# A change to a kernel

A Trainium2 kernel in raw Bass. Each change is traced through the code before it is run; then its result is given, and at the end why.

## The inputs

From the reference program:

~~~python
D_MODEL = 1024
BATCH = 1
SEQ = 1024
DEPTH = 2
DEC_BATCH = 8
DEC_SEQ = 8
PAST_LEN = 8192
PAGE_SIZE = 128
HEAD_DIM = 64
A_WIDTH = D_MODEL // 4
B_WIDTH = D_MODEL // 2
C_WIDTH = D_MODEL - A_WIDTH - B_WIDTH
A_HEADS = A_WIDTH // HEAD_DIM
B_HEADS = B_WIDTH // HEAD_DIM
B_KV_HEADS = B_HEADS // 2
C_HEADS = C_WIDTH // HEAD_DIM
MIX_WIDTH = A_WIDTH + B_WIDTH + C_WIDTH
IDX_HEADS = 8
IDX_DIM = 64
TOPK_MAX = 256
Q_BLOCK = 128
ROT_DIM = HEAD_DIM // 4
ROPE_THETA = 500000.0
MLSTM_CHUNK = 64
DECAY_LORA = 64
AAA_LORA = 64
GATE_LORA = 128
RWKV_LN_EPS = 64e-5
NORM_EPS = 1e-6
D_FF = ((8 * D_MODEL + 767) // 768) * 256
A_SPLITS = (A_WIDTH, A_WIDTH, A_WIDTH, A_WIDTH, 2 * A_HEADS)
B_SPLITS = (B_WIDTH, B_KV_HEADS * HEAD_DIM, B_KV_HEADS * HEAD_DIM,
            IDX_HEADS * IDX_DIM, IDX_DIM, IDX_HEADS)
C_SPLITS = (C_WIDTH, C_WIDTH, C_WIDTH, DECAY_LORA, AAA_LORA, GATE_LORA)
A_PROJ = sum(A_SPLITS)
B_PROJ = sum(B_SPLITS)
C_PROJ = sum(C_SPLITS)
~~~

The reference program's inputs, by name, type and shape:

~~~text
x_prompt: float32 [1, 1024, 1024]
x_sample: float32 [8, 8, 1024]
cache_k: float32 [2, 640, 128, 4, 64]
cache_v: float32 [2, 640, 128, 4, 64]
cache_idx_k: float32 [2, 640, 128, 64]
state_mlstm_C: float32 [2, 8, 4, 64, 64]
state_mlstm_n: float32 [2, 8, 4, 64]
state_mlstm_m: float32 [2, 8, 4]
state_rwkv_shift: float32 [2, 8, 1024]
state_rwkv_S: float32 [2, 8, 4, 64, 64]
page_table: int32 [8, 64]
norm_mix: float32 [2, 1024]
w_in: float32 [2, 1024, 3664]
mlstm_gate_b: float32 [2, 8]
mlstm_norm: float32 [2, 256]
rwkv_mu: float32 [2, 1024]
rwkv_w0: float32 [2, 256]
rwkv_w2: float32 [2, 64, 256]
rwkv_a0: float32 [2, 256]
rwkv_a2: float32 [2, 64, 256]
rwkv_g2: float32 [2, 128, 256]
rwkv_k_k: float32 [2, 256]
rwkv_k_a: float32 [2, 256]
rwkv_r_k: float32 [2, 4, 64]
rwkv_ln_w: float32 [2, 256]
rwkv_ln_b: float32 [2, 256]
w_out: float32 [2, 1024, 1024]
norm_ffn: float32 [2, 1024]
w_gate: float32 [2, 1024, 2816]
w_up: float32 [2, 1024, 2816]
w_down: float32 [2, 2816, 1024]
norm_final: float32 [1024]
~~~

## The kernel

This version passes the check below. Parts that the changes do not touch are left out, as marked.

~~~python
from contextlib import ExitStack
import math
import numpy as np
import concourse.bass as bass
from concourse import mybir
F32 = mybir.dt.float32
U32 = mybir.dt.uint32
I32 = mybir.dt.int32
ALU = mybir.AluOpType
ACT = mybir.ActivationFunctionType
AX = mybir.AxisListType.X
P = 128
D = 1024
KT = D // P
SEQ = 1024
# ... lines 16 to 19 left out
NT = SEQ // P
TILES = NT + 1
ROWS = TILES * P
# ... lines 23 to 36 left out
DFF = 2816
FT = DFF // P
# ... lines 39 to 53 left out
class Stage:
# ... lines 55 to 57 left out
        self.ctx = ExitStack()
        self.sems = []
        return self
    def sb(self, name, shape, dt=F32):
        return self.ctx.enter_context(self.nc.sbuf_tensor(name, shape, dt, allow_name_mangling=True))
    def ps(self, name, shape):
        return self.ctx.enter_context(self.nc.psum_tensor(name, shape, F32, allow_name_mangling=True))
    def sem(self, name):
        s = self.nc.alloc_semaphore(name=f"{name}_{self.nc.next_id()}")
        self.sems.append(s)
        return s
    def close_sems(self):
        self.nc.all_engine_barrier()
        self.nc.clear_and_free_semaphores(self.sems)
        self.nc.all_engine_barrier()
        self.sems = []
# ... lines 74 to 77 left out
class Chain:
    def __init__(self, eng, sem, base=0):
        self.eng, self.sem, self.base, self.n = eng, sem, base, 0
    def __call__(self, ins):
        self.n += 1
        ins.then_inc(self.sem, 1)
        self.eng.wait_ge(self.sem, self.base + self.n)
def rows_at(ap, r0, n=P):
    return ap[bass.ds(r0, n), :]
def layer(ap, l):
    names = " ".join(f"a{i}" for i in range(len(ap.shape) - 1))
    return ap[bass.ds(l, 1)].rearrange(f"o {names} -> (o a0) {names[3:]}") if len(ap.shape) > 2 else ap[bass.ds(l, 1), :]
def all_rows(ap, n=P):
    return ap.partition_broadcast(n)
PROJ_CHUNKS = [(0, 512), (512, 512), (1024, 8), (B0, 512), (BK0, 512), (BIQ0, 512), (BIK0, 72),
               (C0, 512), (C0 + 512, 512)]
def stage_project(nc, l, io, sc, const):
    with Stage(nc) as st:
        w = st.sb("w_in", [P, KT, P_IN])
        g = st.sb("g_mix", [P, D])
        x = st.sb("x_tile", [P, D])
        sq = st.sb("sq", [P, D])
        xT = st.sb("xT", [P, KT, P])
        pr = st.sb("proj", [P, P_IN])
        stat = st.sb("stat", [P, 4])
# ... lines 103 to 107 left out
        pt = [st.ps(f"pt{i}", [P, 4, P]) for i in range(3)]
        w_loaded = st.sem("w_loaded")
        with nc.Block() as block:
            @block.sync
            def _(sp):
                for k in range(KT):
                    sp.dma_start(w[:, k, :], layer(io["w_in"], l)[k * P:(k + 1) * P, :]).then_inc(w_loaded, 16)
                sp.dma_start(g[:, :], all_rows(layer(io["norm_mix"], l)[0, :])).then_inc(w_loaded, 16)
                sp.wait_ge(w_loaded, 16 * (KT + 1))
        st.close_sems()
        with nc.Fori(0, TILES) as i:
            x_loaded = st.sem("x_loaded")
            sumsq = st.sem("sumsq")
            root = st.sem("root")
            normed = st.sem("normed")
# ... lines 123 to 126 left out
            chain_s = st.sem("dve_chain")
# ... lines 128 to 130 left out
            stored = st.sem("stored")
            with nc.Block() as block:
# ... lines 133 to 155 left out
                def _(act):
                    act.wait_ge(x_loaded, 32)
                    act.activation(sq[:, :], x[:, :], ACT.Square, accum_out=stat[:, 0:1]).then_inc(sumsq, 1)
                    act.wait_ge(sumsq, 1)
                    act.activation(stat[:, 1:2], stat[:, 0:1], ACT.Sqrt, bias=const["eps"][:, 0:1], scale=1.0 / D).then_inc(root, 1)
                    for n, (c0, cw) in enumerate(PROJ_CHUNKS):
                        act.wait_ge(chunk_done, n + 1)
                        act.activation(pr[:, c0:c0 + cw], pp[n % 4][:, 0:cw], ACT.Copy).then_inc(chunk_out, 1)
# ... lines 164 to 197 left out
                def _(pe):
                    ident = const["ident"][:, :]
# ... lines 200 to 240 left out
def stage_mlstm(nc, l, io, sc, const):
    H1 = HD + 1
    def group(seqs, W, tiles, row0, tag):
        G, L = seqs, W // seqs
        with Stage(nc) as st:
# ... lines 246 to 290 left out
            ident = const["ident"]
            loaded = st.sem("loaded")
# ... lines 293 to 335 left out
            def body(i):
                S_ = st.sem
# ... lines 338 to 341 left out
                kw_r, st_p, chain_s, ms_r, rt_r, og_e, y_r, stored = S_("kw_ready"), S_("state_psum"), S_("dve_chain"), S_("ms"), S_("root"), S_("og_exp"), S_("y_ready"), S_("stored")
# ... lines 343 to 345 left out
                    def _(sp):
                        rr = i * P + row0
                        sp.dma_start(a[:, :], rows_at(sc["pa"], rr)).then_inc(a_loaded, 16)
                        sp.wait_ge(y_r, 1)
                        sp.dma_start(sc["y"][bass.ds(rr, W), 0:AW], og[0:W, 1, :]).then_inc(stored, 16)
                        sp.wait_ge(stored, 16)
# ... lines 352 to 515 left out
            stored = st.sem("stored")
# ... lines 517 to 529 left out
                def _(dve):
                    for bb in range(G):
                        dve.wait_ge(turned, bb + 1)
                        dve.tensor_copy(nat[:, bb, :, :].rearrange("p h k -> p (h k)"), pC[bb % 2][0:HD, 0:2 * P]).then_inc(copied, 1)
                    dve.wait_ge(turned, G + 1)
                    dve.tensor_copy(nn[:, :].rearrange("p (a k) -> p a k", k=HD), pq[0:G, 0:4, 0:HD]).then_inc(copied, 1)
                @block.sync
                def _(sp):
                    sp.wait_ge(copied, G + 1)
                    for bb in range(G):
                        sp.dma_start(layer(io[tag + "_mlstm_C"], l)[bb].rearrange("h v k -> v h k"), nat[:, bb]).then_inc(stored, 16)
                    sp.dma_start(layer(io[tag + "_mlstm_n"], l).rearrange("b h k -> b (h k)"), nn[:, :]).then_inc(stored, 16)
                    with nc.allow_non_contiguous_dma(reason="a few state words"):
                        sp.dma_start(layer(io[tag + "_mlstm_m"], l).rearrange("b h -> h b"), mp[:, :]).then_inc(stored, 16)
                    sp.wait_ge(stored, 16 * (G + 2))
    group(1, P, NT, 0, "p")
    group(DB, NS, 1, SEQ, "s")
def stage_rwkv(nc, l, io, sc, const):
    def group(seqs, W, tiles, row0, tag):
# ... lines 549 to 554 left out
        with Stage(nc) as st:
# ... lines 556 to 597 left out
            ident = const["ident"]
# ... lines 599 to 605 left out
            loaded = st.sem("loaded")
# ... lines 607 to 645 left out
            def body(i):
                S_ = st.sem
                x_loaded, shifted, lora_in, lora_p, lora_T, lora_o, g_out = (S_(n) for n in ("x_loaded", "shifted", "lora_in", "lora_T_psum", "lora_T", "lora_out", "g_out"))
# ... lines 649 to 652 left out
                var_r, std_r, y_r, stored, chain_s, msk_r = (S_(n) for n in ("var", "std", "y_ready", "stored", "dve_chain", "masked"))
                with nc.Block() as block:
                    @block.sync
                    def _(sp):
                        rr = i * P + row0
                        sp.dma_start(x[:, :], rows_at(sc["pc"], rr)).then_inc(x_loaded, 16)
                        sp.dma_start(pv[:, :], rows_at(sc["prev"], rr)).then_inc(x_loaded, 16)
                        sp.wait_ge(y_r, 1)
                        sp.dma_start(sc["y"][bass.ds(rr, W), AW + BW:D], yq[0:W, :, :].rearrange("p h d -> p (h d)")).then_inc(stored, 16)
                        sp.wait_ge(stored, 16)
# ... lines 663 to 897 left out
            stored = st.sem("stored")
            with nc.Block() as block:
                @block.tensor
                def _(pe):
                    for bb in range(NG):
                        if bb >= 2:
                            pe.wait_ge(copied, bb - 1)
                        for k in range(CH):
                            ins = pe.transpose(bk[bb % 2][0:HD, k * HD:(k + 1) * HD], ST[:, k, bb, :], ident[0:HD, 0:HD])
                        ins.then_inc(turned, 1)
                @block.vector
                def _(dve):
                    for bb in range(NG):
                        dve.wait_ge(turned, bb + 1)
                        dve.tensor_copy(nat[:, bb, :, :], hv(bk[bb % 2], HD)).then_inc(copied, 1)
                @block.sync
                def _(sp):
                    sp.wait_ge(copied, NG)
                    for bb in range(NG):
                        sp.dma_start(layer(io[tag + "_rwkv_S"], l)[bb].rearrange("h v k -> v h k"), nat[:, bb]).then_inc(stored, 16)
                    sp.wait_ge(stored, 16 * NG)
    group(1, P, NT, 0, "p")
    group(DB, NS, 1, SEQ, "s")
def stage_prompt_dsa(nc, l, io, sc, const):
    STRUCK = -3e38
    with Stage(nc) as st:
# ... lines 924 to 938 left out
        ps = [st.ps(f"ps{b}", [P, 2, 512]) for b in range(2)]
        pt = st.ps("pt", [P, 2, 4, P])
        po = [st.ps(f"po{b}", [P, 512]) for b in range(2)]
        ident = const["ident"]
        loaded = st.sem("loaded")
        with nc.Block() as block:
            @block.sync
            def _(sp):
                sp.dma_start(kT[:, :, :], sc["kT"][:, :, 0:SEQ].rearrange("a p n -> p a n")).then_inc(loaded, 16)
                sp.dma_start(ikT[:, :], sc["ikT"][:, 0:SEQ]).then_inc(loaded, 16)
                sp.dma_start(v[:, :, :], sc["v"][0:SEQ, :].rearrange("(t p) n -> p t n", p=P)).then_inc(loaded, 16)
                sp.wait_ge(loaded, 48)
        st.close_sems()
        def tile(i):
# ... lines 953 to 956 left out
            s_p, s_r, mx_r, p_r, pt_p, pt_a, pt_d, o_p, o_r, stored, chain_s = (st.sem(n) for n in (
                "s_psum", "s_ready", "max_ready", "p_ready", "pT_psum", "pT_act", "pT_dve", "o_psum", "o_ready", "stored", "dve_chain"))
            with nc.Block() as block:
                @block.sync
                def _(sp):
                    c = slice(i * P, (i + 1) * P)
                    sp.dma_start(iqT[:, :, :], sc["iqT"][:, :, c].rearrange("a p n -> p a n")).then_inc(q_loaded, 16)
                    sp.dma_start(iw[:, 0, :], sc["iw"][c, :]).then_inc(q_loaded, 16)
                    sp.dma_start(qT[:, :, :], sc["qT"][:, :, c].rearrange("a p n -> p a n")).then_inc(q_loaded, 16)
                    sp.wait_ge(o_r, BH)
                    sp.dma_start(sc["y"][c, AW:AW + BW], o[:, :, :].rearrange("p h d -> p (h d)")).then_inc(stored, 16)
                    sp.wait_ge(stored, 16)
# ... lines 969 to 1009 left out
                def _(act):
                    for h in range(IH):
# ... lines 1012 to 1014 left out
                        act.activation(rl[h % 2][:, 0:N], ps[h % 2][:, :, :].rearrange("p a n -> p (a n)")[:, 0:N], ACT.Relu, scale=HD ** -0.5).then_inc(idx_r, 1)
                    for h in range(BH):
# ... lines 1017 to 1019 left out
                        act.activation(pr[h % 2][:, 0:N], s[h % 2][:, 0:N], ACT.Exp, bias=mx[:, 1, h:h + 1], scale=HD ** -0.5,
                                       accum_out=mx[:, 2, h:h + 1]).then_inc(p_r, 1)
# ... lines 1022 to 1025 left out
                        act.activation(pT[h % 2][:, 0:m, :], pt[:, 0, 0:m, :], ACT.Copy).then_inc(pt_a, 1)
                @block.vector
                def _(dve):
# ... lines 1029 to 1059 left out
                    for h in range(BH):
                        if h + 1 < BH:
                            mask_and_max(h + 1)
                        if nch > 1:
# ... lines 1064 to 1066 left out
                            dve.tensor_copy(pT[h % 2][:, 4:i + 1, :], pt[:, 1, 0:i - 3, :]).then_inc(pt_d, 1)
# ... lines 1068 to 1071 left out
            st.close_sems()
# ... lines 1073 to 1079 left out
def stage_sample_index(nc, l, io, sc, const):
    table = io["cache_idx_k"].rearrange("l n (c o) d -> (l n c) (o d)", o=OFFS)
    with Stage(nc) as st:
# ... lines 1083 to 1092 left out
        pt = [st.ps(f"pt{b}", [P, 4, P]) for b in range(2)]
        pi = [st.ps(f"pi{b}", [P, 512]) for b in range(2)]
        pw = [st.ps(f"pw{b}", [DT, 2, 512]) for b in range(2)]
        ident = const["ident"]
        zeroed = st.sem("zeroed")
        chain_s = st.sem("dve_chain")
        loaded = st.sem("loaded")
        pages = st.sb("pages", [P, 2 * DB], I32)
        with nc.Block() as block:
            @block.sync
            def _(sp):
                sp.dma_start(pages[:, :], io["pages"]).then_inc(loaded, 16)
                sp.dma_start(ikn[:, :], sc["ikT"][0:HD, SEQ:SEQ + NS]).then_inc(loaded, 16)
                sp.wait_ge(loaded, 32)
            @block.vector
            def _(dve):
                chain = Chain(dve, chain_s)
                dve.memset(iq[:, :, :, :], 0.0)
                dve.wait_ge(loaded, 32)
# ... lines 1112 to 1117 left out
        st.close_sems()
        with nc.Fori(0, DB) as b:
            (idx_r, got0, got1, got2, got3, q_loaded, pk_r, kt_p, kt_r, i_p, i_r, w_p, w_r, n_p, n_r, nw_p, nw_r, stored, chain_s) = (st.sem(n) for n in (
# ... lines 1121 to 1123 left out
            with nc.Block() as block:
                @block.gpsimd
                def _(pool):
                    pool.wait_ge(idx_r, 1)
                    for n in range(4):
                        pool.indirect_dma_start(ik[n][:, :], None, table, bass.IndirectOffsetOnAxis(ap=idx[:, n:n + 1], axis=0)).then_inc(got[n], 16)
                @block.sync
                def _(sp):
# ... lines 1132 to 1142 left out
                    for f in range(2):
                        sp.dma_start(sc["score"][bass.ds(b * DT + f * NS, DT), :], rows[:, f, :]).then_inc(stored, 16)
                    sp.dma_start(sc["score_new"][bass.ds(b * DT, DT), :], rown[:, :]).then_inc(stored, 16)
# ... lines 1146 to 1196 left out
                def _(dve):
                    chain = Chain(dve, chain_s)
                    dve.tensor_copy(idx[:, :], const["runs"][:, bass.ds(b * 2, 2), :].rearrange("p f j -> p (f j)")).then_inc(idx_r, 1)
# ... lines 1200 to 1204 left out
                    def copy_kt(m):
# ... lines 1206 to 1208 left out
                        dve.tensor_copy(kt[m % 2][:, :, :], pt[m % 2][:, :, :]).then_inc(kt_r, 1)
# ... lines 1210 to 1223 left out
            st.close_sems()
def stage_sample_select(nc, l, io, sc, const):
    with Stage(nc) as st:
# ... lines 1227 to 1238 left out
        loaded, cand_r, moved, merged, spread, sel_r, stored, chain_s, new_r = (st.sem(n) for n in (
            "loaded", "cand_ready", "moved", "merged", "spread", "sel_ready", "stored", "dve_chain", "new_ready"))
        with nc.Block() as block:
            @block.sync
            def _(sp):
                for q in range(4):
                    sp.dma_start(s[:, q * 1024:(q + 1) * 1024], sc["score"][:, q * 1024:(q + 1) * 1024]).then_inc(loaded, 16)
                sp.dma_start(cm[:, 2 * TOPK:], sc["score_new"]).then_inc(loaded, 16)
# ... lines 1247 to 1259 left out
            def _(dve):
                chain = Chain(dve, chain_s)
                dve.memset(ones[:, :], 1.0)
                dve.wait_ge(loaded, 80)
# ... lines 1264 to 1293 left out
def stage_sample_attend(nc, l, io, sc, const):
# ... lines 1295 to 1307 left out
    with Stage(nc) as st:
# ... lines 1309 to 1325 left out
        pt = [st.ps(f"pt{b}", [P, 4, P]) for b in range(2)]
# ... lines 1327 to 1330 left out
        ident = const["ident"]
        loaded = st.sem("loaded")
# ... lines 1333 to 1337 left out
        with nc.Block() as block:
            @block.sync
            def _(sp):
                sp.dma_start(rows, sc["bias"]).then_inc(b_loaded, 16)
                sp.dma_start(S[1][0:NS, 0, :], sc["bias_new"]).then_inc(b_loaded, 16)
                sp.dma_start(kn[:, :, :], sc["kT"][:, :, SEQ:SEQ + NS].rearrange("a p n -> p a n")).then_inc(loaded, 16)
                sp.dma_start(qs[:, :, :], sc["qT"][:, :, SEQ:SEQ + NS].rearrange("a p n -> p a n")).then_inc(loaded, 16)
                sp.dma_start(vn[:, :], sc["v"][SEQ:SEQ + NS, :]).then_inc(loaded, 16)
                sp.wait_ge(loaded, 48)
            @block.tensor
            def _(pe):
# ... lines 1349 to 1355 left out
                pe.transpose(pn[0:NS, 0:NS], S[1][0:NS, 0, :], ident[0:NS, 0:NS]).then_inc(b_p, 1)
# ... lines 1357 to 1367 left out
        st.close_sems()
        with nc.Fori(0, DB - U + 1, U) as b:
            (idx_r, q_r, kt_p, kt_d, kt_c, s_p, s_r, sn_r, n_p, mx_r, mxT_p, dg_r, nm_p, sub_r, e_r, den_r, den_p, den_u, v_u, o_p, y_r, chain_s) = (st.sem(n) for n in (
# ... lines 1371 to 1374 left out
            def arrived(eng, g):
                eng.wait_ge(got[g % RING], 16 * (g // RING + 1))
            with nc.Block() as block:
                @block.gpsimd
                def _(pool):
                    pool.wait_ge(idx_r, 1)
                    for g, (kind, u, n) in enumerate(gathers):
# ... lines 1382 to 1387 left out
                        pool.indirect_dma_start(ring[g % RING][:, :], None, tk if kind == "k" else tv,
                                                bass.IndirectOffsetOnAxis(ap=idx[:, u, n:n + 1], axis=0)).then_inc(got[g % RING], 16)
                @block.sync
                def _(sp):
                    for u in range(U):
                        c = bass.ds((b + u) * DT + SEQ, DT)
# ... lines 1394 to 1399 left out
                def _(pe):
                    qd = lambda u, a: q[u % 2][:, a, :, :, :].rearrange("p e g t -> p (e g t)")
                    def turn(u, m):
# ... lines 1403 to 1408 left out
                        for k in range(4):
                            r = (m % 8 * 2) * KW + k * P
                            ins = pe.transpose(pt[M % 2][:, k, :], ring[g % RING][:, r:r + P], ident[:, :])
# ... lines 1412 to 1427 left out
                    def turn_max(u):
# ... lines 1429 to 1431 left out
                        pe.transpose(px[0:NR, 128:256], mx[:, :], ident[:, :]).then_inc(mxT_p, 1)
# ... lines 1433 to 1464 left out
                def _(act):
# ... lines 1466 to 1468 left out
                    for u in range(U):
                        for m in range(1, STEPS, 2):
# ... lines 1471 to 1474 left out
                            act.activation(kt[1][:, :, :], pt[1][:, :, :], ACT.Copy).then_inc(kt_c, 1)
# ... lines 1476 to 1479 left out
                def _(dve):
                    chain = Chain(dve, chain_s)
                    rt = lambda ap: ap.rearrange("p (r t) -> p r t", t=DT)
                    def place_scores(u, k):
                        bank = STEPS // 4 * u + k
                        dve.wait_ge(s_p, 4 * (bank + 1))
                        dve.tensor_tensor(S[u % 2][:, 8 * k:8 * k + 8, :].rearrange("p n (r t) -> p n r t", t=DT),
                                          pS[bank % 2][:, :, :].rearrange("p n (r t) -> p n r t", t=DT),
                                          bT[:, 8 * k:8 * k + 8, bass.ds((b + u) * DT, DT)].unsqueeze(2).to_broadcast([P, 8, BH, DT]), ALU.add).then_inc(s_r, 1)
# ... lines 1489 to 1492 left out
                    def row_max(u):
# ... lines 1494 to 1496 left out
                        dve.tensor_scalar(dg[:, :], ident[0:NR, 0:NR], mr[:, 1:2], None, ALU.mult).then_inc(dg_r, 1)
# ... lines 1498 to 1506 left out
                    def finish(u):
                        dve.wait_ge(den_p, u + 1)
                        dve.reciprocal(mr[:, 2:3], px[0:NR, 400:401]).then_inc(den_u, 1)
# ... lines 1510 to 1516 left out
                    for u in range(U):
                        ins = dve.tensor_copy(idx[:, u, :], const["runs"][:, bass.ds((b + u) * 2, 2), :].rearrange("p f j -> p (f j)"))
                    ins.then_inc(idx_r, 1)
                    for u in range(U):
                        if u >= 2:
                            dve.wait_ge(s_p, STEPS * (u - 1))
                        for e in range(2):
                            r = slice(HD * e, HD * e + HD)
                            for a in range(2):
                                ins = dve.tensor_copy(q[u % 2][r, a, e, :, :], qs[r, 2 * a:2 * a + 2, bass.ds((b + u) * DT, DT)])
# ... lines 1527 to 1531 left out
                        dve.tensor_tensor(rt(S[u % 2][0:NS, NTL - 1, :]), rt(pn[0:NS, 0:NR]),
                                          bnT[:, bass.ds((b + u) * DT, DT)].unsqueeze(1).to_broadcast([NS, BH, DT]), ALU.add).then_inc(sn_r, 1)
                        for m in range(0, STEPS, 2):
# ... lines 1535 to 1538 left out
                            dve.tensor_copy(kt[0][:, :, :], pt[0][:, :, :]).then_inc(kt_d, 1)
# ... lines 1540 to 1545 left out
                            if u and m == 10:
                                subtract(u - 1)
                            if u and m == 18:
                                add_up(u - 1)
                        place_scores(u, STEPS // 4 - 1)
                        if u:
                            finish(u - 1)
                    take_max(U - 1)
                    row_max(U - 1)
                    subtract(U - 1)
# ... lines 1556 to 1660 stand in the diff
        sg = [st.sb(f"sig{b}", [P, 512]) for b in range(2)]
# ... lines 1662 to 1668 stand in the diff
        stored = [st.sem(f"stored{b}") for b in range(2)]
        with nc.Block() as block:
            @block.sync
            def _(sp):
                def load(b, f):
                    for k, which in enumerate(("w_gate", "w_up")):
                        sp.dma_start(wb[b][:, k, :, :], layer(io[which], l)[:, bass.ds(f * P, P)].rearrange("(k p) n -> p k n", p=P)).then_inc(w_loaded[b], 16)
# ... lines 1676 to 1685 stand in the diff
                        load(b, f + 2 + b)
                for b in range(2):
                    store(b, FT - 2)
                for b in range(2):
# ... lines 1690 to 1697 stand in the diff
                        for n, (c0, cw) in enumerate(FF_COLS):
                            pe.wait_ge(used, NC * f + NC * b + n + 1)
                            for which, bank, done in ((0, pg[n], gate_done), (1, pu[n], up_done)):
                                for k in range(KT):
                                    ins = pe.matmul(bank[:, 0:cw], wb[b][:, which, k, :], nT[:, k, c0:c0 + cw], start=(k == 0), stop=(k == KT - 1))
                                ins.then_inc(done, 1)
            @block.scalar
            def _(act):
                with act.Fori(0, FT - 1, 2) as f:
                    for m in range(2 * NC):
                        c0, cw = FF_COLS[m % NC]
                        act.wait_ge(gate_done, NC * f + m + 1)
                        act.wait_ge(used, NC * f + m + 2)
                        act.activation(e[m % 2][:, 0:cw], pg[m % NC][:, 0:cw], ACT.Exp, scale=-1.0).then_inc(exped, 1)
                        act.activation(gate[m % 2][:, 0:cw], pg[m % NC][:, 0:cw], ACT.Copy).then_inc(gate_out, 1)
            @block.vector
            def _(dve):
                dve.memset(sg[0][:, 0:1], 0.0).then_inc(used, NC)
                with dve.Fori(0, FT - 1, 2) as f:
                    chain = Chain(dve, chain_s, 9 * f)
                    for m in range(2 * NC):
                        c0, cw = FF_COLS[m % NC]
                        dve.wait_ge(exped, NC * f + m + 1)
                        chain(dve.tensor_scalar(sg[m % 2][:, 0:cw], e[m % 2][:, 0:cw], 1.0, None, ALU.add))
                        chain(dve.reciprocal(e[m % 2][:, 0:cw], sg[m % 2][:, 0:cw]))
                        dve.wait_ge(gate_out, NC * f + m + 1)
                        chain(dve.tensor_tensor(sg[m % 2][:, 0:cw], gate[m % 2][:, 0:cw], e[m % 2][:, 0:cw], ALU.mult))
                        dve.wait_ge(up_done, NC * f + m + 1)
# ... lines 1726 to 1784 stand in the diff
        g = st.sb("g_final", [P, D])
        sq = st.sb("sq", [P, D])
        stat = st.sb("stat", [P, 4])
        def body(i, rows, out):
            x_loaded = st.sem("x_loaded")
            sumsq = st.sem("sumsq")
            root = st.sem("root")
            chain_s = st.sem("dve_chain")
            normed = st.sem("normed")
            stored = st.sem("stored")
            with nc.Block() as block:
                @block.sync
                def _(sp):
                    sp.dma_start(x[:, :], rows_at(sc["x"], i * P)).then_inc(x_loaded, 16)
                    sp.dma_start(g[:, :], all_rows(io["norm_final"])).then_inc(x_loaded, 16)
                    sp.wait_ge(normed, 1)
                    sp.dma_start(out, sq[0:rows, :]).then_inc(stored, 16)
                    sp.wait_ge(stored, 16)
                @block.scalar
                def _(act):
                    act.wait_ge(x_loaded, 32)
                    act.activation(sq[:, :], x[:, :], ACT.Square, accum_out=stat[:, 0:1]).then_inc(sumsq, 1)
                    act.wait_ge(sumsq, 1)
                    act.activation(stat[:, 1:2], stat[:, 0:1], ACT.Sqrt, bias=const["eps"][:, 0:1], scale=1.0 / D).then_inc(root, 1)
                @block.vector
                def _(dve):
                    chain = Chain(dve, chain_s)
                    dve.wait_ge(root, 1)
                    chain(dve.reciprocal(stat[:, 2:3], stat[:, 1:2]))
                    dve.scalar_tensor_tensor(out=sq[:, :], in0=x[:, :], scalar=stat[:, 2:3], in1=g[:, :],
                                             op0=ALU.mult, op1=ALU.mult).then_inc(normed, 1)
            st.close_sems()
        with nc.Fori(0, NT) as i:
            body(i, P, rows_at(io["y_prompt"].rearrange("b t n -> (b t) n"), i * P))
        body(NT, NS, io["y_sample"].rearrange("b t n -> (b t) n"))
INPUTS = ['x_prompt', 'x_sample', 'cache_k', 'cache_v', 'cache_idx_k', 'state_mlstm_C', 'state_mlstm_n',
          'state_mlstm_m', 'state_rwkv_shift', 'state_rwkv_S', 'page_table', 'norm_mix', 'w_in', 'mlstm_gate_b',
          'mlstm_norm', 'rwkv_mu', 'rwkv_w0', 'rwkv_w2', 'rwkv_a0', 'rwkv_a2', 'rwkv_g2', 'rwkv_k_k', 'rwkv_k_a',
          'rwkv_r_k', 'rwkv_ln_w', 'rwkv_ln_b', 'w_out', 'norm_ffn', 'w_gate', 'w_up', 'w_down', 'norm_final']
OUTPUTS = [('y_prompt', (1, SEQ, D)), ('y_sample', (DB, DT, D))]
# ... lines 1825 to 1829 left out
def stage_start(nc, io, sc, const):
    with Stage(nc) as st:
# ... lines 1832 to 1834 left out
        with nc.Block() as block:
            @block.vector
            def _(dve):
                dve.memset(const["zeros"][:, :], 0.0).then_inc(made, 1)
                dve.memset(const["eps"][:, :], EPS).then_inc(filled, 1)
                dve.memset(const["ones"][:, :], 1.0).then_inc(filled, 1)
                dve.memset(const["lneps"][:, :], LN_EPS).then_inc(filled, 1)
                dve.memset(const["lbase"][:, :], 0.0).then_inc(filled, 1)
            @block.sync
            def _(sp):
                sp.dma_start(sc["x"][0:SEQ, :], io["x_prompt"].rearrange("b t n -> (b t) n")).then_inc(laid, 16)
                sp.dma_start(sc["x"][SEQ:SEQ + NS, :], io["x_sample"].rearrange("b t n -> (b t) n")).then_inc(laid, 16)
                sp.dma_start(const["ident"][:, :], io["ident"]).then_inc(laid, 16)
# ... lines 1848 to 1850 left out
                sp.dma_start(sc["x"][SEQ + NS:ROWS, :], const["zeros"][0:P - NS, 0:D]).then_inc(laid, 16)
                sp.dma_start(sc["y"][SEQ + NS:ROWS, :], const["zeros"][0:P - NS, 0:D]).then_inc(laid, 16)
                sp.wait_ge(laid, 112)
def build(nc, io):
    sc = {}
    for name, shape in (("x", (ROWS, D)), ("pa", (ROWS, A_PROJ)), ("v", (ROWS, KVH * HD)), ("iw", (ROWS, IH)),
                        ("pc", (ROWS, C_PROJ)), ("prev", (ROWS + 1, C_PROJ)), ("k", (ROWS, KVH * HD)),
                        ("ik", (ROWS, HD)), ("qT", (4, P, ROWS)), ("iqT", (4, P, ROWS)), ("kT", (2, P, ROWS)),
                        ("ikT", (P, ROWS)), ("y", (ROWS, D)),
                        ("nT", (P, KT, ROWS)), ("hT", (FT, P, ROWS)),
                        ("score", (P, HALF)), ("score_new", (NS, NS)), ("bias", (P, HALF)), ("bias_new", (NS, NS))):
        sc[name] = nc.dram_tensor("scratch_" + name, shape, F32).ap()
    with ExitStack() as ctx:
        const = {}
        for name, shape in (("ident", [P, P]), ("zeros", [P, D]), ("eps", [P, 1]), ("ones", [P, P]), ("lneps", [P, 1]),
                            ("masks", [P, NMASK, P])):
            const[name] = ctx.enter_context(nc.sbuf_tensor("c_" + name, shape, F32))
        const["lbase"] = ctx.enter_context(nc.sbuf_tensor("c_lbase", [P, 1], F32))
        const["sub"] = ctx.enter_context(nc.sbuf_tensor("c_sub", [P, 2], F32))
        const["runs"] = ctx.enter_context(nc.sbuf_tensor("c_runs", [P, 2 * DB, 2], U32))
        stage_start(nc, io, sc, const)
        with nc.Fori(0, DEPTH) as l:
            stage_project(nc, l, io, sc, const)
            stage_mlstm(nc, l, io, sc, const)
            stage_rwkv(nc, l, io, sc, const)
            stage_prompt_dsa(nc, l, io, sc, const)
# ... lines 1877 to 1885 stand in the diff
    inv = (500000.0 ** (-np.arange(half, dtype=np.float32) / half)).astype(np.float32)
    pos = np.concatenate([np.arange(SEQ), PAST + np.arange(NS) % DT, np.zeros(P - NS)]).astype(np.float32)
    ang = (pos[:, None] * inv[None, :]).astype(np.float32)
    return np.concatenate([np.cos(ang), np.sin(ang)], axis=1).astype(np.float32)
def mask_tables():
    s = np.arange(P)[:, None]
    t = np.arange(P)[None, :]
    out = []
    out.append(np.where(s <= t, 0.0, NEG))
# ... lines 1895 to 1923 left out
def kernel(**inputs):
# ... lines 1925 to 1927 left out
    arrays, io = {}, {}
    host = {name: np.ascontiguousarray(inputs[name]) for name in INPUTS}
    host["rope"] = rope_table()
    host["ident"] = np.eye(P, dtype=np.float32)
# ... lines 1932 to 1937 left out
        io[name] = nc.dram_tensor("in_" + name, a.shape, mybir.dt.from_np(a.dtype), kind="ExternalInput").ap()
    for name, shape in OUTPUTS:
        io[name] = nc.dram_tensor("out_" + name, shape, F32, kind="ExternalOutput").ap()
# ... lines 1941 to 1943 left out
~~~

## The check

Each version is built for the chip and then run in the instruction-level simulator with its race detector on. The run must end, and the outputs must be finite and agree with the reference within bounds. A version can fail by a data race, a semaphore race, a deadlock, NaN or inf, wrong values, a read of memory that it has not written, or a refusal by the build. The simulator fills memory that was never written with NaN and refuses most reads of bytes that still belong to an earlier tile.

## Change 1, to the kernel above

~~~diff
--- before.py
+++ after.py
@@ -1556,105 +1556,146 @@
                     add_up(U - 1)
                     finish(U - 1)
             st.close_sems()
-def stage_mix_out(nc, l, io, sc, const):
+def nth_load(t, par):
+    return 8 * t + (8 if par else 16)
+def stage_mix_out(nc, l, io, sc, const, nT):
     with Stage(nc) as st:
         w = st.sb("w_out", [P, KT, D])
         g = st.sb("g_ffn", [P, D])
-        x = st.sb("x_tile", [P, D])
-        y = st.sb("y_tile", [P, D])
+        x = [st.sb(f"x_tile{b}", [P, D]) for b in range(2)]
+        y = [st.sb(f"y_tile{b}", [P, D]) for b in range(2)]
         xn = st.sb("xn", [P, D])
         sq = st.sb("sq", [P, D])
-        yT = st.sb("yT", [P, KT, P])
-        nT = st.sb("nT", [P, KT, P])
+        yT = [st.sb(f"yT{b}", [P, KT, P]) for b in range(2)]
         stat = st.sb("stat", [P, 4])
-        pm = [st.ps(f"pm{i}", [P, 512]) for i in range(2)]
+        pm = [[st.ps(f"pm{b}{i}", [P, 512]) for i in range(2)] for b in range(2)]
         pt = [st.ps(f"pt{i}", [P, 4, P]) for i in range(4)]
-        w_loaded = st.sem("w_loaded")
+        w_loaded, g_loaded, yT_psum, yT_ready, mixed, x_new, sumsq, root, chain_s, normed, nT_psum, nT_ready = (st.sem(n) for n in (
+            "w_loaded", "g_loaded", "yT_psum", "yT_ready", "mixed", "x_new", "sumsq", "root", "dve_chain", "normed", "nT_psum", "nT_ready"))
+        y_loaded, x_loaded, stored = ([st.sem(f"{n}{b}") for b in range(2)] for n in ("y_loaded", "x_loaded", "stored"))
+        def tiles(eng, step, tail):
+            step(0, 0, behind=False)
+            with eng.Fori(1, TILES - 3, 2) as i:
+                step(i, 1)
+                step(i + 1, 0)
+            step(TILES - 2, 1)
+            step(TILES - 1, 0, ahead=False)
+            tail(TILES)
         with nc.Block() as block:
             @block.sync
             def _(sp):
-                for k in range(KT):
-                    sp.dma_start(w[:, k, :], layer(io["w_out"], l)[k * P:(k + 1) * P, :]).then_inc(w_loaded, 16)
-                sp.dma_start(g[:, :], all_rows(layer(io["norm_ffn"], l)[0, :])).then_inc(w_loaded, 16)
-                sp.wait_ge(w_loaded, 16 * (KT + 1))
-        st.close_sems()
-        with nc.Fori(0, TILES) as i:
-            y_loaded = st.sem("y_loaded")
-            x_loaded = st.sem("x_loaded")
-            yT_psum = st.sem("yT_psum")
-            yT_ready = st.sem("yT_ready")
-            mixed = st.sem("mixed")
-            x_new = st.sem("x_new")
-            sumsq = st.sem("sumsq")
-            root = st.sem("root")
-            chain_s = st.sem("dve_chain")
-            normed = st.sem("normed")
-            nT_psum = st.sem("nT_psum")
-            nT_ready = st.sem("nT_ready")
-            stored = st.sem("stored")
-            with nc.Block() as block:
-                @block.sync
-                def _(sp):
-                    r = i * P
-                    sp.dma_start(y[:, :], rows_at(sc["y"], r)).then_inc(y_loaded, 16)
-                    sp.dma_start(x[:, :], rows_at(sc["x"], r)).then_inc(x_loaded, 16)
-                    sp.wait_ge(x_new, 2)
-                    sp.dma_start(rows_at(sc["x"], r), x[:, :]).then_inc(stored, 16)
-                    sp.wait_ge(nT_ready, 2)
-                    sp.dma_start(sc["nT"][:, :, bass.ds(r, P)], nT[:, :, :]).then_inc(stored, 16)
-                    sp.wait_ge(stored, 32)
-                @block.tensor
-                def _(pe):
-                    ident = const["ident"][:, :]
-                    pe.wait_ge(y_loaded, 16)
+                def load(t, b):
+                    sp.dma_start(y[b][:, :], rows_at(sc["y"], t * P)).then_inc(y_loaded[b], 16)
+                    sp.dma_start(x[b][:, :], rows_at(sc["x"], t * P)).then_inc(x_loaded[b], 16)
+                def step(t, b, more=True):
+                    sp.wait_ge(x_new, 2 * t + 2)
+                    sp.dma_start(rows_at(sc["x"], t * P), x[b][:, :]).then_inc(stored[b], 16)
+                    sp.wait_ge(stored[b], nth_load(t, b))
+                    if more:
+                        sp.wait_ge(normed, t + 1)
+                        load(t + 2, b)
+                load(0, 0)
+                sp.dma_start(w[:, 0:4, :], layer(io["w_out"], l)[0:4 * P, :].rearrange("(k p) n -> p k n", p=P)).then_inc(w_loaded, 16)
+                sp.dma_start(w[:, 4:8, :], layer(io["w_out"], l)[4 * P:, :].rearrange("(k p) n -> p k n", p=P)).then_inc(w_loaded, 16)
+                sp.dma_start(g[:, :], all_rows(layer(io["norm_ffn"], l)[0, :])).then_inc(g_loaded, 16)
+                load(1, 1)
+                with sp.Fori(0, TILES - 4, 2) as i:
+                    step(i, 0)
+                    step(i + 1, 1)
+                step(TILES - 3, 0)
+                step(TILES - 2, 1, more=False)
+                step(TILES - 1, 0, more=False)
+            @block.tensor
+            def _(pe):
+                ident = const["ident"][:, :]
+                def turn_in(t, b):
+                    pe.wait_ge(y_loaded[b], nth_load(t, b))
+                    pe.wait_ge(yT_ready, 2 * t)
                     for k in range(KT):
-                        ins = pe.transpose(pt[k // 4][:, k % 4, :], y[:, k * P:(k + 1) * P], ident)
+                        ins = pe.transpose(pt[k // 4][:, k % 4, :], y[b][:, k * P:(k + 1) * P], ident)
                         if k % 4 == 3:
                             ins.then_inc(yT_psum, 1)
-                    pe.wait_ge(yT_ready, 2)
-                    for n in range(2):
-                        for k in range(KT):
-                            ins = pe.matmul(pm[n][:, :], yT[:, k, :], w[:, k, n * 512:(n + 1) * 512],
-                                            start=(k == 0), stop=(k == KT - 1))
-                        ins.then_inc(mixed, 1)
-                    pe.wait_ge(normed, 1)
+                def turn_out(t):
+                    pe.wait_ge(normed, t)
+                    pe.wait_ge(nT_ready, 2 * t - 2)
                     for k in range(KT):
                         ins = pe.transpose(pt[2 + k // 4][:, k % 4, :], xn[:, k * P:(k + 1) * P], ident)
                         if k % 4 == 3:
                             ins.then_inc(nT_psum, 1)
-                @block.scalar
-                def _(act):
-                    act.wait_ge(yT_psum, 2)
-                    act.activation(yT[:, 4:8, :], pt[1][:, :, :], ACT.Copy).then_inc(yT_ready, 1)
-                    act.wait_ge(x_new, 2)
-                    act.activation(sq[:, :], x[:, :], ACT.Square, accum_out=stat[:, 0:1]).then_inc(sumsq, 1)
-                    act.wait_ge(sumsq, 1)
+                def step(t, b, ahead=True, behind=True):
+                    if ahead:
+                        turn_in(t + 1, 1 - b)
+                    pe.wait_ge(yT_ready, 2 * t + 2)
+                    for n in range(2):
+                        for k in range(KT):
+                            ins = pe.matmul(pm[b][n][:, :], yT[b][:, k, :], w[:, k, n * 512:(n + 1) * 512],
+                                            start=(k == 0), stop=(k == KT - 1))
+                        ins.then_inc(mixed, 1)
+                    if behind:
+                        turn_out(t)
+                turn_in(0, 0)
+                pe.wait_ge(w_loaded, 32)
+                tiles(pe, step, turn_out)
+            @block.scalar
+            def _(act):
+                def turn_in(t, b, first=False):
+                    act.wait_ge(yT_psum, 2 * t + 2)
+                    if not first:
+                        act.wait_ge(mixed, 2 * t - 2)
+                    act.activation(yT[b][:, 4:8, :], pt[1][:, :, :], ACT.Copy).then_inc(yT_ready, 1)
+                def norm(t, b):
+                    act.wait_ge(x_new, 2 * t)
+                    act.activation(sq[:, :], x[b][:, :], ACT.Square, accum_out=stat[:, 0:1]).then_inc(sumsq, 1)
+                    act.wait_ge(sumsq, t)
                     act.activation(stat[:, 1:2], stat[:, 0:1], ACT.Sqrt, bias=const["eps"][:, 0:1], scale=1.0 / D).then_inc(root, 1)
-                    act.wait_ge(nT_psum, 2)
-                    act.activation(nT[:, 4:8, :], pt[3][:, :, :], ACT.Copy).then_inc(nT_ready, 1)
-                @block.vector
-                def _(dve):
-                    chain = Chain(dve, chain_s)
-                    dve.wait_ge(yT_psum, 1)
-                    dve.tensor_copy(yT[:, 0:4, :], pt[0][:, :, :]).then_inc(yT_ready, 1)
-                    dve.wait_ge(x_loaded, 16)
+                    act.wait_ge(nT_psum, 2 * t)
+                    act.activation(nT[:, 4:8, bass.ds((t - 1) * P, P)], pt[3][:, :, :], ACT.Copy).then_inc(nT_ready, 1)
+                def step(t, b, ahead=True, behind=True):
+                    if ahead:
+                        turn_in(t + 1, 1 - b)
+                    if behind:
+                        norm(t, 1 - b)
+                turn_in(0, 0, first=True)
+                tiles(act, step, lambda t: norm(t, 0))
+            @block.vector
+            def _(dve):
+                def turn_in(t, b, first=False):
+                    dve.wait_ge(yT_psum, 2 * t + 1)
+                    if not first:
+                        dve.wait_ge(mixed, 2 * t - 2)
+                    dve.tensor_copy(yT[b][:, 0:4, :], pt[0][:, :, :]).then_inc(yT_ready, 1)
+                def norm(t, b):
+                    chain = Chain(dve, chain_s, t - 1)
+                    dve.wait_ge(root, t)
+                    chain(dve.reciprocal(stat[:, 2:3], stat[:, 1:2]))
+                    dve.wait_ge(nT_psum, 2 * t - 2)
+                    dve.scalar_tensor_tensor(out=xn[:, :], in0=x[b][:, :], scalar=stat[:, 2:3], in1=g[:, :],
+                                             op0=ALU.mult, op1=ALU.mult).then_inc(normed, 1)
+                def turn_out(t):
+                    dve.wait_ge(nT_psum, 2 * t - 1)
+                    dve.tensor_copy(nT[:, 0:4, bass.ds((t - 1) * P, P)], pt[2][:, :, :]).then_inc(nT_ready, 1)
+                def step(t, b, ahead=True, behind=True):
+                    if ahead:
+                        turn_in(t + 1, 1 - b)
+                    if behind:
+                        norm(t, 1 - b)
+                    dve.wait_ge(x_loaded[b], nth_load(t, b))
                     for n in range(2):
-                        dve.wait_ge(mixed, n + 1)
+                        dve.wait_ge(mixed, 2 * t + n + 1)
                         c = slice(n * 512, (n + 1) * 512)
-                        dve.tensor_tensor(x[:, c], pm[n][:, :], x[:, c], ALU.add).then_inc(x_new, 1)
-                    dve.wait_ge(root, 1)
-                    chain(dve.reciprocal(stat[:, 2:3], stat[:, 1:2]))
-                    dve.wait_ge(x_new, 2)
-                    dve.scalar_tensor_tensor(out=xn[:, :], in0=x[:, :], scalar=stat[:, 2:3], in1=g[:, :],
-                                             op0=ALU.mult, op1=ALU.mult).then_inc(normed, 1)
-                    dve.wait_ge(nT_psum, 1)
-                    dve.tensor_copy(nT[:, 0:4, :], pt[2][:, :, :]).then_inc(nT_ready, 1)
-            st.close_sems()
+                        dve.tensor_tensor(x[b][:, c], pm[b][n][:, :], x[b][:, c], ALU.add).then_inc(x_new, 1)
+                    if behind:
+                        turn_out(t)
+                def tail(t):
+                    norm(t, 0)
+                    turn_out(t)
+                turn_in(0, 0, first=True)
+                dve.wait_ge(g_loaded, 16)
+                tiles(dve, step, tail)
 FF_COLS = ((0, 512), (512, 512), (1024, 128))
-def stage_ffn_up(nc, l, io, sc, const):
+def ffn_up(nc, l, io, sc, const, nT, w_down, wd_loaded):
     NC = len(FF_COLS)
     with Stage(nc) as st:
-        nT = st.sb("nT", [P, KT, ROWS])
         wb = [st.sb(f"wgu{b}", [P, 2, KT, P]) for b in range(2)]
         e = [st.sb(f"exp_neg{b}", [P, 512]) for b in range(2)]
         gate = [st.sb(f"gate{b}", [P, 512]) for b in range(2)]
@@ -1662,7 +1703,6 @@
         h = [st.sb(f"hT{b}", [P, ROWS]) for b in range(2)]
         pg = [st.ps(f"pg{i}", [P, 512]) for i in range(NC)]
         pu = [st.ps(f"pu{i}", [P, 512]) for i in range(NC)]
-        n_loaded = [st.sem(f"norm_loaded{k}") for k in range(2)]
         w_loaded = [st.sem(f"w_loaded{b}") for b in range(2)]
         gate_done, up_done, exped, gate_out, used, chain_s = (st.sem(n) for n in (
             "gate_done", "up_done", "exped", "gate_out", "used", "dve_chain"))
@@ -1676,10 +1716,10 @@
                 def store(b, f):
                     sp.wait_ge(used, NC * f + NC * (b + 2))
                     sp.dma_start(sc["hT"][bass.ds(f + b, 1), :, :].rearrange("o p n -> (o p) n"), h[b][:, :]).then_inc(stored[b], 16)
-                sp.dma_start(nT[:, 0:KT // 2, :], sc["nT"][:, 0:KT // 2, :]).then_inc(n_loaded[0], 16)
                 load(0, 0)
-                sp.dma_start(nT[:, KT // 2:, :], sc["nT"][:, KT // 2:, :]).then_inc(n_loaded[1], 16)
                 load(1, 1)
+                for k in range(0, FT, 2):
+                    sp.dma_start(w_down[:, k:k + 2, :], layer(io["w_down"], l)[k * P:(k + 2) * P, :].rearrange("(k p) n -> p k n", p=P)).then_inc(wd_loaded, 16)
                 with sp.Fori(0, FT - 3, 2) as f:
                     for b in range(2):
                         store(b, f)
@@ -1690,8 +1730,6 @@
                     sp.wait_ge(stored[b], 8 * FT)
             @block.tensor
             def _(pe):
-                for k in range(2):
-                    pe.wait_ge(n_loaded[k], 16)
                 with pe.Fori(0, FT - 1, 2) as f:
                     for b in range(2):
                         pe.wait_ge(w_loaded[b], 16 * f + 32)
@@ -1726,59 +1764,70 @@
                         if m % NC == 0:
                             dve.wait_ge(stored[m // NC], 8 * f)
                         dve.tensor_tensor(h[m // NC][:, c0:c0 + cw], pu[m % NC][:, 0:cw], sg[m % 2][:, 0:cw], ALU.mult).then_inc(used, 1)
-def stage_ffn_down(nc, l, io, sc, const):
+def ffn_down(nc, l, io, sc, const, w, w_loaded):
     with Stage(nc) as st:
-        w = st.sb("w_down", [P, FT, D])
         h = [st.sb(f"hT{b}", [P, FT, P]) for b in range(2)]
-        x = st.sb("x_tile", [P, D])
-        pm = [st.ps(f"pm{i}", [P, 512]) for i in range(2)]
-        loaded = st.sem("loaded")
+        x = [st.sb(f"x_tile{b}", [P, D]) for b in range(2)]
+        pm = [[st.ps(f"pm{b}{i}", [P, 512]) for i in range(2)] for b in range(2)]
+        h_loaded, x_loaded, stored = ([st.sem(f"{n}{b}") for b in range(2)] for n in ("h_loaded", "x_loaded", "stored"))
+        down = st.sem("down")
+        x_new = st.sem("x_new")
         hT = sc["hT"].rearrange("f p n -> p f n")
         with nc.Block() as block:
             @block.sync
             def _(sp):
-                sp.dma_start(h[0][:, :, :], hT[:, :, 0:P]).then_inc(loaded, 16)
-                for k in range(0, FT, 2):
-                    sp.dma_start(w[:, k:k + 2, :], layer(io["w_down"], l)[k * P:(k + 2) * P, :].rearrange("(k p) n -> p k n", p=P)).then_inc(loaded, 16)
-                sp.wait_ge(loaded, 16 * (1 + FT // 2))
-        st.close_sems()
-        def body(i, b, more):
-            h_next = st.sem("h_next")
-            x_loaded = st.sem("x_loaded")
-            down = st.sem("down")
-            x_new = st.sem("x_new")
-            stored = st.sem("stored")
-            with nc.Block() as block:
-                @block.sync
-                def _(sp):
-                    r = i * P
-                    sp.dma_start(x[:, :], rows_at(sc["x"], r)).then_inc(x_loaded, 16)
+                def load(t, b):
+                    sp.dma_start(h[b][:, :, :], hT[:, :, bass.ds(t * P, P)]).then_inc(h_loaded[b], 16)
+                    sp.dma_start(x[b][:, :], rows_at(sc["x"], t * P)).then_inc(x_loaded[b], 16)
+                def step(t, b, more=True):
+                    sp.wait_ge(x_new, 2 * t + 2)
+                    sp.dma_start(rows_at(sc["x"], t * P), x[b][:, :]).then_inc(stored[b], 16)
+                    sp.wait_ge(stored[b], nth_load(t, b))
                     if more:
-                        sp.dma_start(h[1 - b][:, :, :], hT[:, :, bass.ds(r + P, P)]).then_inc(h_next, 16)
-                    sp.wait_ge(x_new, 2)
-                    sp.dma_start(rows_at(sc["x"], r), x[:, :]).then_inc(stored, 16)
-                    sp.wait_ge(stored, 16)
-                    if more:
-                        sp.wait_ge(h_next, 16)
-                @block.tensor
-                def _(pe):
+                        load(t + 2, b)
+                load(0, 0)
+                load(1, 1)
+                with sp.Fori(0, TILES - 4, 2) as i:
+                    step(i, 0)
+                    step(i + 1, 1)
+                step(TILES - 3, 0)
+                step(TILES - 2, 1, more=False)
+                step(TILES - 1, 0, more=False)
+            @block.tensor
+            def _(pe):
+                def step(t, b):
+                    pe.wait_ge(h_loaded[b], nth_load(t, b))
                     for n in range(2):
                         for k in range(FT):
-                            ins = pe.matmul(pm[n][:, :], h[b][:, k, :], w[:, k, n * 512:(n + 1) * 512],
+                            ins = pe.matmul(pm[b][n][:, :], h[b][:, k, :], w[:, k, n * 512:(n + 1) * 512],
                                             start=(k == 0), stop=(k == FT - 1))
                         ins.then_inc(down, 1)
-                @block.vector
-                def _(dve):
-                    dve.wait_ge(x_loaded, 16)
+                pe.wait_ge(w_loaded, 16 * (FT // 2))
+                step(0, 0)
+                with pe.Fori(1, TILES - 1, 2) as i:
+                    step(i, 1)
+                    step(i + 1, 0)
+            @block.vector
+            def _(dve):
+                def step(t, b):
+                    dve.wait_ge(x_loaded[b], nth_load(t, b))
                     for n in range(2):
-                        dve.wait_ge(down, n + 1)
+                        dve.wait_ge(down, 2 * t + n + 1)
                         c = slice(n * 512, (n + 1) * 512)
-                        dve.tensor_tensor(x[:, c], pm[n][:, :], x[:, c], ALU.add).then_inc(x_new, 1)
-            st.close_sems()
-        with nc.Fori(0, NT - 1, 2) as i:
-            body(i, 0, True)
-            body(i + 1, 1, True)
-        body(NT, 0, False)
+                        dve.tensor_tensor(x[b][:, c], pm[b][n][:, :], x[b][:, c], ALU.add).then_inc(x_new, 1)
+                step(0, 0)
+                with dve.Fori(1, TILES - 1, 2) as i:
+                    step(i, 1)
+                    step(i + 1, 0)
+def stage_mix_ffn(nc, l, io, sc, const):
+    with ExitStack() as ctx:
+        nT = ctx.enter_context(nc.sbuf_tensor("nT", [P, KT, ROWS], F32, allow_name_mangling=True))
+        stage_mix_out(nc, l, io, sc, const, nT)
+        with Stage(nc) as st:
+            w = st.sb("w_down", [P, FT, D])
+            wd_loaded = st.sem("w_down_loaded")
+            ffn_up(nc, l, io, sc, const, nT, w, wd_loaded)
+            ffn_down(nc, l, io, sc, const, w, wd_loaded)
 def stage_final(nc, io, sc, const):
     with Stage(nc) as st:
         x = st.sb("x_tile", [P, D])
@@ -1877,9 +1926,7 @@
             stage_sample_index(nc, l, io, sc, const)
             stage_sample_select(nc, l, io, sc, const)
             stage_sample_attend(nc, l, io, sc, const)
-            stage_mix_out(nc, l, io, sc, const)
-            stage_ffn_up(nc, l, io, sc, const)
-            stage_ffn_down(nc, l, io, sc, const)
+            stage_mix_ffn(nc, l, io, sc, const)
         stage_final(nc, io, sc, const)
 def rope_table():
     half = 8
~~~

### Trace

1. Hunks in order.
 - `nth_load(t, par)` is new: a DMA semaphore target per buffer parity.
 - `stage_mix_out` becomes one block over all tiles. `x`, `y`, `yT` and `pm` are doubled, and `nT` is passed in as [P, KT, ROWS]. Each of sync, tensor, scalar and vector has its own `Fori`. Semaphores count over all tiles.
 - `ffn_up` loses its `nT` loads and `n_loaded`, and gains eleven `w_down` DMAs on `wd_loaded`.
 - `ffn_down` becomes one block with double `h`, `x` and `pm`.
 - `stage_mix_ffn` holds `nT` and `w_down` across the stages, and `build` calls it.

2. Load targets. Even t gives `8*t + 16`: t = 0, 2, 8 give 16, 32, 80, which is the first, second and fifth load of buffer 0. Odd t gives `8*t + 8`: t = 1, 3, 7 give 16, 32, 64. These match the loads per buffer, with TILES = 9.

3. Loop bounds in `stage_mix_out`. `sp.Fori(0, 5, 2)` takes i = 0, 2, 4, so steps 0 to 5 run, then 6, 7 and 8; the loads made are 2 to 8. `eng.Fori(1, 6, 2)` takes 1, 3, 5, so steps 1 to 6 run between step 0 and steps 7, 8, then `tail(9)`. Every tile is covered once on each engine.

4. PSUM. `pm` has 4 tiles of 2 KiB and `pt` 4 tiles of 2 KiB, 8 banks in all. Is `pm[b]` free when tile t writes it? Before step t, PE ran `turn_out(t - 1)`, which waits `normed >= t - 1`. That follows `root` t-1, which follows `x_new >= 2*(t-1)`, the adds of tile t-2. For t = 2: normed 1, x_new 2. The reuse is ordered.

5. `yT[b]` reuse. `wait_ge(mixed, 2 * t - 2)` for tile 2 asks for 2, tile 0's two matmul groups. `pt[0]` and `pt[1]` are rewritten after `yT_ready >= 2*t`. Can one engine supply both increments? ACT's increment for tile t needs `yT_psum` 2t+2, which PE gives only after both earlier evacuations. It cannot.

6. `xn`, `pt[2]`, `pt[3]`. `norm(t)` waits `nT_psum >= 2t-2` before writing `xn`, the end of the previous transposes. `turn_out(t)` on PE waits `nT_ready >= 2t-2`, so both banks are empty. `stat[:, 2:3]` goes through the chain with base t-1 and one increment per tile: target t.

7. `x[b]` reload. The sync queue has
 `sp.wait_ge(x_new, 2 * t + 2)`, the store, `sp.wait_ge(stored[b], nth_load(t, b))`, then
 `sp.wait_ge(normed, t + 1)` and `load(t + 2, b)`.
 The normed wait protects `x[b]` from being overwritten before `norm` reads it, so the data side is safe. But `load` also brings in `y[b]` for tile t+2. Question: can `normed` reach t+1 before anything needs `y` of tile t+2?

8. Vector queue by hand.
 - `turn_in(0, 0, first=True)`: waits yT_psum 1, yT_ready increment.
 - `g_loaded` 16.
 - `step(0, 0, behind=False)`: `turn_in(1, 1)` waits yT_psum 3 and mixed 0; no `norm`; then adds for tile 0 on mixed 1 and 2, giving x_new = 2.
 - `step(1, 1)`: `ahead` is true, so `turn_in(2, 0)` comes first, with `dve.wait_ge(yT_psum, 2 * t + 1)` = 5. Only after it comes `norm(1, 0)`, whose `scalar_tensor_tensor` makes normed = 1.

9. Tensor queue by hand.
 - `turn_in(0, 0)`: y_loaded[0] 16, yT_psum to 2.
 - w_loaded 32.
 - `step(0, 0)`: `turn_in(1, 1)` waits y_loaded[1] 16 and yT_ready 2, then yT_psum goes to 4. Matmuls of tile 0 take mixed to 2. No `turn_out`.
 - `step(1, 1)`: `turn_in(2, 0)` waits `y_loaded[0] >= nth_load(2, 0)` = 32. yT_psum stands at 4.

10. Sync queue by hand.
 - `load(0, 0)`, weights, `g`, `load(1, 1)`: y_loaded[0] = 16 and y_loaded[1] = 16.
 - `step(0, 0)`: x_new 2 is met by step 8; tile 0 of x is stored; stored[0] 16 is met.
 - `sp.wait_ge(normed, 1)`: normed is 0. `load(2, 0)` stands behind this wait.

11. The cycle closes. Sync waits for normed 1, which only vector's `norm(1, 0)` increments. Vector waits for yT_psum 5, which only PE's transposes of tile 2 increment. PE waits for y_loaded[0] = 32, which only sync's `load(2, 0)` increments. Is there another producer? `normed` is incremented in one line only, inside `norm`, and `step(0, ...)` was called with `behind=False`, so none ran earlier. `y_loaded[0]` is incremented only in `load`.

12. Scalar, for escape. Its `step(0)` does `turn_in(1, 1)`, with yT_psum 4 met. Its `step(1, 1)` does `turn_in(2, 0)`, waiting yT_psum 6, so it also stops before `norm(1, 0)`, and `root` 1 is never raised either. Both engines block `norm` behind `turn_in`. Each engine's queue is strict FIFO by the Trainium skill's page on the tensor engine, and these waits stand in each engine's own program, so nothing passes them. Timing does not enter: the stop occurs on every schedule.

13. Space. Per partition in the FFN part: `nT` 36 KiB, `w_down` 88 KiB, `wb` 16 KiB, `e`, `gate` and `sg` 12 KiB, `h` 9 KiB, 161 KiB in all. Constants printed with known size add about 5 KiB. `NMASK` is not printed, but each mask is only 0.5 KiB; the usable size is about 208 KiB. `ffn_down` has 36 + 88 + 22 + 8 = 154 KiB. `stage_mix_out` has 36 + 68 = 104 KiB. These leave wide room.

14. `ffn_up`. `nT` is written by ACT and DVE in the earlier stage, with all nine column blocks and both halves of k covered. Whether the ordering between stages needs the exit of `Stage` is left open here, since its lines are left out. `wd_loaded` receives 11 × 16 = 176, and PE waits `16 * (FT // 2)` = 176.

15. `ffn_down`. Sync waits x_new 2t+2 and stored before `load(t + 2, b)`. x_new for tile t needs only matmuls and adds of tile t, so no similar cycle exists. `pm[b]` at tile t is guarded by `h_loaded[b]`, whose load followed x_new of tile t-2. `Fori(1, 8, 2)` gives 1, 3, 5, 7: steps 1 to 8. Sound.

16. Weighing. The printed memory accesses of the new stages appear ordered, and no unlawful operand appears. The one fault is certain: in `stage_mix_out`, at tile 2 of the first layer, sync, tensor and vector wait on each other, with scalar also stuck. No output of the stage reaches an end before that, so the forecast is a deadlock.

Verdict before the run: it deadlocks (chance of passing: 3 in 100).

### Result

The version deadlocked.

~~~text
DeadlockException: Deadlock detected!
simulate(): machine quiescent with 5 timeline(s) still parked — deadlock:
  Core 0: PE waits for SP, SP waits for DVE, DVE waits for PE.
  The program has branches, so an instruction said to be still to come may never run.
  Core 0: PE is stuck at I-11556 (RegisterAlu, just before kernel.py:1615): y_loaded0_11398 (Sem112) is 16 and must be >= 32. SP I-11407 (DMACopy, kernel.py:1588) adds 16 on each pass of its loop, and SP is stuck in that loop at I-13206; 2 more instructions would add to it.
  Core 0: SP is stuck at I-13206 (FusedRegOps, just before kernel.py:1588): normed_11395 (Sem109) is 0 and must be >= 1. DVE I-11850 (TensorScalarPtr, kernel.py:1672) would add 1, but comes 4 instructions after I-11839, where DVE is stuck; 4 more instructions would add to it.
  Core 0: DVE is stuck at I-11839 (RegisterAlu, just before kernel.py:1666): yT_psum_11388 (Sem102) is 4 and must be >= 5. PE I-11510 (Matmult, kernel.py:1615) adds 1 on each pass of its loop, and PE is stuck in that loop at I-11556; 9 more instructions would add to it.
  Core 0: ACT is stuck at I-11744 (RegisterAlu, just before kernel.py:1645): yT_psum_11388 (Sem102) is 4 and must be >= 6. PE I-11510 (Matmult, kernel.py:1615) adds 1 on each pass of its loop, and PE is stuck in that loop at I-11556; 9 more instructions would add to it.
  ... the rest is left out
~~~

## Trying a fix

Step 11 found this cycle: SP's normed 0 against 1, DVE's yT_psum 4 against 5 and PE's y_loaded0 16 against 32. A repair must release y's reload from normed while x's reload keeps it; x_new already proves y[b] consumed.

~~~diff
--- before.py
+++ after.py
@@ -1593,6 +1593,7 @@
                     sp.wait_ge(stored[b], nth_load(t, b))
                     if more:
+                        sp.dma_start(y[b][:, :], rows_at(sc["y"], (t + 2) * P)).then_inc(y_loaded[b], 16)
                         sp.wait_ge(normed, t + 1)
-                        load(t + 2, b)
+                        sp.dma_start(x[b][:, :], rows_at(sc["x"], (t + 2) * P)).then_inc(x_loaded[b], 16)
                 load(0, 0)
                 sp.dma_start(w[:, 0:4, :], layer(io["w_out"], l)[0:4 * P, :].rearrange("(k p) n -> p k n", p=P)).then_inc(w_loaded, 16)
~~~

With x_new at 2, sync loads y of tile 2, so PE, DVE and ACT pass turn_in and normed reaches 1. The earlier overwrite of y[b] is ordered: x_new follows the matmuls, which follow the transposes that read it. Each buffer keeps its load counts, and no space is added. The remaining risk is a fault hidden until now: the hand-over of nT or the w_down loads across stage exits, whose lines are left out. Chance of passing: 83 in 100.

The patched version passed the check.

The run confirms that the split load ends the wait cycle and that the rest of the change passes the simulator; the patched version was not run on a chip. The patch cures the fault and adds no wait. The double buffers and load-ahead remain, and `x`'s reload still waits for `normed`. `ffn_down` needs no such mend, since what its load waits for stands behind no work that needs that load. The try's doubt about stage exits rested on left-out lines. Its "A repair must" is too strict: by the code, `norm` before `turn_in` in the `step` of both ACT and DVE would also open the cycle (not run).

## Why change 1 failed

The deciding rule comes from the code: a wait cannot be met when its sole producer stands behind another wait of the same cycle. Here one wait guarded two buffers that come free at different points, `y[b]` after its transposes and `x[b]` only after its norm.

Before the change, each pass of the loop loaded `y` and `x` of one tile at its start. The next tile's loads stood behind this tile's norm there too, through `sp.wait_ge(nT_ready, 2)`, but that norm stood behind no work on the next tile, so no cycle closed. A chip would hang too (not run), since those increments have no other source.

The trace in hindsight. The forecast was right, and by the real cause. Steps 7 to 11 decided it, with step 11 closing the cycle; step 12's ACT wait for 6 is confirmed as well.

Step 12 is false in "Each engine's queue is strict FIFO by the Trainium skill's page on the tensor engine". That page gives strict FIFO to ScalarE, VectorE and, per Q7, GpSimdE; TensorE has a 64-deep window that can pull LDWEIGHTS ahead. Matmuls stay in program order, and the cycle stands without the claim.

Step 16 is false in "No output of the stage reaches an end before that": by step 10, tile 0 of `x` is stored and `stored[0]` is met before sync stops.

Step 14 left ordering between stages open on left-out `Stage` lines, and step 13 left `NMASK` uncounted. The patched version settles both for the simulator and build only.

To carry over. When a tile loop is pipelined with a load-ahead step, check for each wait before a load whether its producer stands, directly or through other engines, behind work that needs that load. Here `y` was needed before the norm that freed `x`.
